# A change to a kernel

A Trainium2 kernel in Tile. Each change is traced through the code before it is run; then its result is given, and at the end why.

## The inputs

From the reference program:

~~~python
D_MODEL = 1024
BATCH = 1
SEQ = 512
DEPTH = 1
CHUNK = 64
MIX_WIDTH = D_MODEL
CONV_W = MIX_WIDTH // 2
LRU_W = MIX_WIDTH - CONV_W
N_CONV_HEADS = 8
N_LRU_HEADS = 8
CONV_HD = CONV_W // N_CONV_HEADS
LRU_HD = LRU_W // N_LRU_HEADS
SHORT_CONV_K = 3
LRU_CONV_K = 4
LRU_C = 8.0
N_IN = 3 * CONV_W + 2 * LRU_W
PEER_HEADS = 8
PEER_TOPK = 16
N_KEYS = 128
N_EXPERTS = N_KEYS * N_KEYS
PEER_DK = 128
PEER_DK_HALF = PEER_DK // 2
PEER_BLOCK = 128
EPS = 1e-6
kernel_name = "hybrid_conv_rglru_peer_adaln_block"
_drawn_inputs = setup_inputs
def setup_inputs(seed: int = 0) -> dict:
    key = jax.random.key(seed)
    ks = jax.random.split(key, 24)
    f32 = jnp.float32
    L = DEPTH
    def nrm(k, shape, scale):
        return jax.random.normal(k, shape, f32) * scale
    a8 = jax.random.uniform(ks[13], (L, N_LRU_HEADS, LRU_HD), f32, 0.9, 0.999)
    a_base = a8 ** (1.0 / LRU_C)
    lru_lambda = jnp.log(a_base) - jnp.log1p(-a_base)
    return {
        "x": nrm(ks[0], (BATCH, SEQ, D_MODEL), 1.0),
        "c": nrm(ks[1], (BATCH, D_MODEL), 1.0),
        "w_ada": nrm(ks[2], (L, D_MODEL, 6 * D_MODEL), 0.5 * D_MODEL ** -0.5),
        "b_ada": nrm(ks[3], (L, 6 * D_MODEL), 0.02),
        "norm1_g": 1.0 + nrm(ks[4], (L, D_MODEL), 0.02),
        "w_in": nrm(ks[5], (L, D_MODEL, N_IN), D_MODEL ** -0.5),
        "conv_a_w": nrm(ks[6], (L, SHORT_CONV_K, CONV_W), SHORT_CONV_K ** -0.5),
        "conv_b_w": nrm(ks[7], (L, LRU_CONV_K, LRU_W), LRU_CONV_K ** -0.5),
        "conv_b_b": nrm(ks[8], (L, LRU_W), 0.02),
        "w_r": nrm(ks[9], (L, N_LRU_HEADS, LRU_HD, LRU_HD), LRU_HD ** -0.5),
        "b_r": nrm(ks[10], (L, N_LRU_HEADS, LRU_HD), 0.02),
        "w_i": nrm(ks[11], (L, N_LRU_HEADS, LRU_HD, LRU_HD), LRU_HD ** -0.5),
        "b_i": nrm(ks[12], (L, N_LRU_HEADS, LRU_HD), 0.02),
        "lru_lambda": lru_lambda,
        "gn_a": 1.0 + nrm(ks[14], (L, CONV_W), 0.02),
        "gn_b": 1.0 + nrm(ks[15], (L, LRU_W), 0.02),
        "w_out": nrm(ks[16], (L, MIX_WIDTH, D_MODEL), MIX_WIDTH ** -0.5),
        "norm2_g": 1.0 + nrm(ks[17], (L, D_MODEL), 0.02),
        "w_q": nrm(ks[18], (L, D_MODEL, PEER_HEADS * PEER_DK), D_MODEL ** -0.5),
        "sub_keys": nrm(ks[19], (L, PEER_HEADS, 2, N_KEYS, PEER_DK_HALF), PEER_DK_HALF ** -0.5),
        "expert_u": nrm(ks[20], (L, N_EXPERTS, D_MODEL), D_MODEL ** -0.5),
        "expert_v": nrm(ks[21], (L, N_EXPERTS, D_MODEL), PEER_HEADS ** -0.5),
        "final_g": 1.0 + nrm(ks[22], (D_MODEL,), 0.02),
    }
def setup_inputs(seed=0):
    import zlib
    import numpy as np
    out = dict(_drawn_inputs(seed))
    spreads = {}
    factors = {'norm1_g': 5.495,
     'conv_b_b': 3.281,
     'b_r': 53.912,
     'b_i': 48.931,
     'gn_a': 22.112,
     'gn_b': 53.321,
     'norm2_g': 29.417,
     'final_g': 22.299}
    for name, (base, spread) in spreads.items():
        noise = np.random.default_rng([zlib.crc32(name.encode()), seed]).standard_normal(out[name].shape)
        drawn = base * np.exp(spread * noise) if base else spread * noise
        out[name] = __import__('jax').numpy.asarray(drawn.astype(out[name].dtype))
    for name, factor in factors.items():
        out[name] = (out[name] * factor).astype(out[name].dtype)
    return out
~~~

## The kernel

This version passes the check below. Parts that the changes do not touch are left out, as marked.

~~~python
from contextlib import ExitStack
from itertools import chain
import concourse.bass as bass
import concourse.tile as tile
from concourse import mybir
from concourse._compat import with_exitstack
F32 = mybir.dt.float32
FR = mybir.dt.float32r
F16 = mybir.dt.float16
I32 = mybir.dt.int32
U32 = mybir.dt.uint32
AF = mybir.ActivationFunctionType
OP = mybir.AluOpType
AX = mybir.AxisListType
T = 512
D = 1024
KB = 8
NT = 4
NE = 128
EPS = 1e-6
SMALL = {}
_off = 0
# ... lines 23 to 26 left out
NSMALL = _off
@with_exitstack
def block_kernel(ctx, tc, xT, small, w_ada1, w_ada, b_ada, w_in, w_r, w_i, w_out, w_q, keys, uT, u, v, final_g, out):
    nc = tc.nc
    PS = bass.MemoryType.PSUM
    const = ctx.enter_context(tc.tile_pool(name="const", bufs=1))
    persist = ctx.enter_context(tc.tile_pool(name="persist", bufs=1))
    wring = ctx.enter_context(tc.tile_pool(name="wring", bufs=2))
    dram = ctx.enter_context(tc.tile_pool(name="dram", bufs=1, space=bass.MemoryType.DRAM))
    def sm(name, lo=0, n=None):
        o, w = SMALL[name]
        return small_sb[:, o + lo:o + lo + (w if n is None else n)]
    small_sb = const.tile([128, NSMALL], F32, name="small_sb")
    nc.sync.dma_start(small_sb, small)
    ii = const.tile([128, 128], I32, name="ii")
    nc.gpsimd.iota(ii, pattern=[[1, 128]], base=0, channel_multiplier=-1)
    ident = const.tile([128, 128], F32, name="ident")
    nc.vector.tensor_scalar(ident, ii, 0.0, None, op0=OP.is_equal)
    iota = const.tile([128, 128], F32, name="iota")
    nc.gpsimd.iota(iota, pattern=[[1, 128]], base=0, channel_multiplier=0, allow_small_or_imprecise_dtypes=True)
    ones = const.tile([128, 1], F32, name="ones")
    nc.vector.memset(ones, 1.0)
    hind = const.tile([128, 2], F32, name="hind")
# ... lines 50 to 52 left out
    sel2 = const.tile([128, XB], F32, name="sel2")
    nc.vector.tensor_add(sel2, ident[:, 0:XB], ident[:, XB:2 * XB])
    h2 = persist.tile([128, 2, KB, T], FR, name="h2")
    h2h, h2l = h2[:, 0], h2[:, 1]
    def load_w(src):
        raw = wring.tile([128, KB, 128], F32, name="wraw", bufs=WR)
        nc.sync.dma_start(raw, src)
        return raw
    def high(raw):
        hi = wring.tile([128, KB, 128], FR, name="whi", bufs=WB)
        nc.scalar.activation(hi, raw, AF.Copy)
        return hi
    def low(raw, hi):
        lo = wring.tile([128, KB, 128], FR, name="wlo", bufs=WB)
        nc.vector.tensor_sub(lo, raw, hi.bitcast(F32))
        return lo
    def split_w(raw):
        hi = high(raw)
        return hi, low(raw, hi)
    def mm3(ps, hi, lo, xh, xl, ks, first, last):
        for k in ks:
            nc.tensor.matmul(ps, hi[:, k, :], xh(k), start=first and k == ks[0], stop=False)
            nc.tensor.matmul(ps, hi[:, k, :], xl(k), start=False, stop=False)
            nc.tensor.matmul(ps, lo[:, k, :], xh(k), start=False, stop=last and k == ks[-1])
    pro = ExitStack()
    pers2 = pro.enter_context(tc.tile_pool(name="pers2", bufs=1))
    xs = pers2.tile([128, KB, T], F32, name="xs")
    for k in range(0, KB, 2):
        nc.sync.dma_start(xs[:, k:k + 2, :], xT[k * 128:(k + 2) * 128, :].rearrange("(k p) t -> p k t", p=128))
    keys_sb = pers2.tile([128, 8, 128], F32, name="keys_sb")
    psA = pro.enter_context(tc.tile_pool(name="psA", bufs=1, space=PS))
    psZ = pro.enter_context(tc.tile_pool(name="psZ", bufs=1, space=PS))
    sq_pool = pro.enter_context(tc.tile_pool(name="sq", bufs=2))
    sqa = pers2.tile([128, T], F32, name="sqa")
    adac = const.tile([128, 48], F32, name="adac")
    def rsqrt_small(dst, src, scale, n):
        m = const.tile([128, 64], F32, name="rs_m")[:, :n]
        t = const.tile([128, 64], F32, name="rs_t")[:, :n]
        nc.vector.tensor_scalar(m, src, scale, EPS, op0=OP.mult, op1=OP.add)
        nc.scalar.activation(t, m, AF.Sqrt)
        nc.vector.reciprocal(dst, t)
        nc.vector.tensor_mul(t, dst, dst)
        nc.vector.tensor_mul(t, t, m)
        nc.vector.tensor_scalar(t, t, -0.5, 1.5, op0=OP.mult, op1=OP.add)
        nc.vector.tensor_mul(dst, dst, t)
    order = []
    for cb in range(4):
        order += [12 + cb, 16 + cb, 4 + cb, 8 + cb, cb]
    raws, zsp = {}, {}
    adx = ExitStack()
    ada_pool = adx.enter_context(tc.tile_pool(name="ada", bufs=2, side="right"))
    def ada_group(g):
        pr = psA.tile([128, T], F32, name="ps_row")
        nc.vector.memset(pr, 0.0)
        for k in range(KB):
            wt = ada_pool.tile([128, 2048], F32, name="wada")
            nc.sync.dma_start(wt, w_ada[k * 128:(k + 1) * 128, (g - 1) * 2048:g * 2048])
            for b in range(4):
                nc.tensor.matmul(pr[32 * b:32 * b + 1, :], cs[:, k:k + 1], wt[:, b * 512:(b + 1) * 512],
                                 start=(k == 0), stop=(k == KB - 1), skip_group_check=True)
            yield
        row = ada_pool.tile([128, T], F32, name="row", bufs=2)
        nc.scalar.activation(row, pr, AF.Copy)
        pc = psA.tile([128, 4, 128], F32, name="ps_row")
        for j in range(4):
            nc.tensor.transpose(pc[:, j, :], row[:, j * 128:(j + 1) * 128], ident)
        o = SMALL["b_ada"][0] + g * 16
        nc.vector.tensor_add(adac[:, g * 16:(g + 1) * 16].rearrange("p (b j) -> p b j", b=4),
                             pc.rearrange("p j (b r) -> p b j r", r=32)[:, :, :, 0],
                             small_sb[:, o:o + 16].rearrange("p (b j) -> p b j", b=4))
        return row
    cs = const.tile([128, KB], F32, name="cs")
    nc.scalar.activation(cs, sm("c"), AF.Silu)
    pst = psA.tile([128, NT], F32, name="ps_col")
    def stat(src, first, last):
        for t in range(NT):
            nc.tensor.matmul(pst[:, t:t + 1], src[:, t * 128:(t + 1) * 128], ones,
                             start=first and t == 0, stop=last and t == NT - 1, skip_group_check=True)
    def sq_sum(k, split):
        if k == 0:
            nc.scalar.activation(sqa, xs[:, 0, :], AF.Square)
            return
        sq = sq_pool.tile([128, T], F32, name="sq")
        nc.scalar.activation(sq, xs[:, k, :], AF.Square)
        if k < KB - 1 or not split:
            nc.vector.tensor_add(sqa, sqa, sq)
        if k == KB - 1:
            stat(sqa, True, not split)
            if split:
                stat(sq, False, True)
    def rows_of(ps, rstd):
        for t in range(NT):
            nc.tensor.matmul(ps[:, t * 128:(t + 1) * 128], rstd[:, t:t + 1].to_broadcast([128, 128]), ident,
                             start=True, stop=True)
    for k in range(KB):
        sq_sum(k, False)
    rstd1 = const.tile([128, NT], F32, name="rstd1")
    rsqrt_small(rstd1, pst, 1.0 / D, NT)
    psr = psA.tile([128, T], F32, name="ps_rs")
    rows_of(psr, rstd1)
    a0 = ExitStack()
    ada0 = a0.enter_context(tc.tile_pool(name="ada0", bufs=12))
    xn1 = ada0.tile([128, KB, T], F32, name="xn1", bufs=1)
    def ada_quarter(j):
        pr = psZ.tile([128, 256], F32, name="ps_g", bufs=2)
        nc.vector.memset(pr, 0.0)
        for k2 in range(4):
            wt = ada0.tile([128, 2, 2, 256], F32, name="wada0")
            nc.sync.dma_start(wt.rearrange("p a b c -> p (a b c)"), w_ada1[4 * j + k2])
            for b in range(4):
                nc.tensor.matmul(pr[32 * b:32 * b + 1, :], cs[:, 2 * k2 + b // 2:2 * k2 + b // 2 + 1],
                                 wt[:, b // 2, b % 2, :], start=(k2 == 0), stop=(k2 == 3), skip_group_check=True)
        row = ada0.tile([128, 256], F32, name="row0", bufs=2)
        nc.scalar.activation(row, pr, AF.Copy)
        pc = psA.tile([128, 2, 128], F32, name="ps_row")
        for i in range(2):
            nc.tensor.transpose(pc[:, i, :], row[:, i * 128:(i + 1) * 128], ident)
        pcv = pc.rearrange("p i (b r) -> p b i r", r=32)[:, :, :, 0]
        o = SMALL["b_ada"][0]
        ks = slice(2 * j, 2 * j + 2)
        dst = adac[:, 0:16].rearrange("p (b k) -> p b k", b=2)[:, :, ks]
        nc.vector.tensor_add(dst, pcv[:, 0:2], small_sb[:, o:o + 16].rearrange("p (b k) -> p b k", b=2)[:, :, ks])
        nc.vector.tensor_add(dst, dst, pcv[:, 2:4])
        nc.vector.scalar_tensor_tensor(A1[:, ks], adac[:, 8 + 2 * j:10 + 2 * j], 1.0, sm("n1g")[:, ks],
                                       op0=OP.add, op1=OP.mult)
    A1 = const.tile([128, KB], F32, name="A1")
    h1h, h1l = h2h, h2l
    def modulate(t1, k, A, B, hh, hl, full=None):
        f = sq_pool.tile([128, T], F32, name="mfull")
        nc.vector.tensor_scalar(f, t1, A[:, k:k + 1], B[:, k:k + 1], op0=OP.mult, op1=OP.add)
        nc.scalar.activation(hh[:, k, :], t1, AF.Identity, scale=A[:, k:k + 1], bias=B[:, k:k + 1])
        nc.vector.tensor_sub(hl[:, k, :], f, hh[:, k, :].bitcast(F32))
        if full is not None:
            full(k, f)
    for j in range(4):
        ada_quarter(j)
        for k in (2 * j, 2 * j + 1):
            nc.vector.tensor_mul(xn1[:, k, :], xs[:, k, :], psr)
        for k in (2 * j, 2 * j + 1):
            modulate(xn1[:, k, :], k, A1, adac[:, 0:8], h1h, h1l)
        if j < 3:
            raws[order[j]] = load_w(w_in[order[j]])
    a0.close()
    sp = const.tile([128, 4], F32, name="sp")
    l4 = const.tile([128, 8, 4], F32, name="l4")
    lam = sm("lam")
    z_, tn, e_, w_, w2, ac = (l4[:, i, :] for i in range(6))
    nc.vector.tensor_scalar(z_, lam, -1.0, None, op0=OP.mult)
    nc.vector.tensor_tensor(z_, z_, lam, op=OP.max)
    nc.scalar.activation(tn, z_, AF.Tanh, scale=1.0 / 16)
    nc.vector.tensor_scalar(e_, tn, 1.0, None, op0=OP.add)
    nc.vector.reciprocal(e_, e_)
    nc.vector.tensor_scalar(tn, tn, -1.0, 1.0, op0=OP.mult, op1=OP.add)
    nc.vector.tensor_mul(e_, e_, tn)
    for _ in range(3):
        nc.vector.tensor_mul(e_, e_, e_)
    nc.vector.tensor_scalar(w_, e_, 2.0, None, op0=OP.add)
    nc.vector.reciprocal(w_, w_)
    nc.vector.tensor_mul(w_, w_, e_)
    nc.vector.tensor_mul(w2, w_, w_)
    nc.vector.memset(ac, 1.0 / 15)
    for n in range(6, -1, -1):
        nc.vector.tensor_mul(ac, ac, w2)
        nc.vector.tensor_scalar(ac, ac, 1.0 / (2 * n + 1), None, op0=OP.add)
    nc.vector.tensor_mul(ac, ac, w_)
    nc.vector.tensor_scalar(z_, lam, -1.0, 0.0, op0=OP.mult, op1=OP.max)
    nc.vector.tensor_scalar(ac, ac, 8.0, None, op0=OP.mult)
    nc.vector.scalar_tensor_tensor(sp, z_, 4.0, ac, op0=OP.mult, op1=OP.add)
    g2d = dram.tile([2, 512], F32, name="g2d")
    mx = ExitStack()
    mixp = mx.enter_context(tc.tile_pool(name="mixp", bufs=1))
    ybuf_h = mixp.tile([128, KB, T], FR, name="ybuf_h")
    ybuf_l = mixp.tile([128, KB, T], FR, name="ybuf_l")
    bd = mixp.tile([128, 2, 4, 128], F32, name="bd")
    nc.vector.memset(bd, 0.0)
    def ada_rest():
        for s in range(2):
            for w, wsrc in enumerate((w_r, w_i)):
                nc.sync.dma_start(bd[64 * s:64 * s + 64, w, :, 64 * s:64 * s + 64],
                                  wsrc[s::2].rearrange("h i j -> i h j"))
        yield
        yield from ada_group(1)
        grow = yield from ada_group(2)
        for b in range(2):
            nc.sync.dma_start(g2d[b:b + 1, :], grow[32 * (2 + b):32 * (2 + b) + 1, :])
        nc.sync.dma_start(keys_sb, keys)
        yield
    ada_it = ada_rest()
    mix = mx.enter_context(tc.tile_pool(name="mix", bufs=1))
    hx = lambda k: h1h[:, k, :]
    lx = lambda k: h1l[:, k, :]
    def zblock(n, name):
# ... lines 245 to 251 left out
        hi, lo = zsp[n]
        ps = psZ.tile([128, T], F32, name=name, bufs=3)
# ... lines 254 to 256 left out
    def head_norm(y, c, g):
        ph = psA.tile([128, NT, 2], F32, name="ps_col")
        sq = sq_pool.tile([128, T], F32, name="sq")
        nc.scalar.activation(sq, y, AF.Square)
        for t in range(NT):
            nc.tensor.matmul(ph[:, t, :], sq[:, t * 128:(t + 1) * 128], hind, start=True, stop=True)
        rs = const.tile([128, 8], F32, name="rs_h", bufs=2)
        rsqrt_small(rs, ph.rearrange("p a c -> p (a c)"), 1.0 / 64, 8)
        pr = psA.tile([128, T], F32, name="ps_row")
        for t in range(NT):
            for s in range(2):
                nc.tensor.matmul(pr[64 * s:64 * s + 64, t * 128:(t + 1) * 128],
                                 rs[:, 2 * t + s:2 * t + s + 1].to_broadcast([128, 64]), ident, start=True, stop=True)
        yn = sq_pool.tile([128, T], F32, name="mfull")
        nc.vector.scalar_tensor_tensor(yn, y, g, pr, op0=OP.mult, op1=OP.mult)
        nc.scalar.activation(ybuf_h[:, c, :], yn, AF.Copy)
        nc.vector.tensor_sub(ybuf_l[:, c, :], yn, ybuf_h[:, c, :].bitcast(F32))
    xpad = mix.tile([128, T + 3], F32, name="xpad")
    nc.vector.memset(xpad[:, 0:3], 0.0)
    vpad = mix.tile([128, T + 2], F32, name="vpad")
    nc.vector.memset(vpad[:, 0:2], 0.0)
    pend = []
    for cb in range(4):
# ... lines 280 to 282 left out
        mt = lambda n: mix.tile([128, T], F32, name=n)
        nc.scalar.activation(xpad[:, 3:], px, AF.Copy)
        xc = mt("xc")
        nc.scalar.activation(xc, px, AF.Identity, scale=sm("cbw", cb * 4 + 3, 1), bias=sm("cbb", cb, 1))
# ... lines 287 to 289 left out
        pg = psZ.tile([128, T], F32, name="ps_g", bufs=2)
        nc.tensor.matmul(pg, bd[:, 0, cb, :], xc, start=True, stop=True)
        pi = psZ.tile([128, T], F32, name="ps_g", bufs=2)
        nc.tensor.matmul(pi, bd[:, 1, cb, :], xc, start=True, stop=True)
        r = mt("r")
        nc.scalar.activation(r, pg, AF.Sigmoid, bias=sm("br", cb, 1))
        ig = mt("ig")
        nc.scalar.activation(ig, pi, AF.Sigmoid, bias=sm("bi", cb, 1))
        s = mt("s")
        nc.scalar.activation(s, r, AF.Tanh, scale=sp[:, cb:cb + 1])
        q = mt("q")
        nc.vector.tensor_scalar(q, s, 1.0, None, op0=OP.add)
        nc.vector.reciprocal(q, q)
        a = mt("a")
        nc.vector.tensor_scalar(a, q, 2.0, -1.0, op0=OP.mult, op1=OP.add)
        nc.scalar.activation(s, s, AF.Sqrt)
        nc.vector.tensor_mul(xc, xc, ig)
        nc.vector.tensor_mul(xc, xc, s)
        nc.vector.scalar_tensor_tensor(xc, xc, 2.0, q, op0=OP.mult, op1=OP.mult)
        h = mt("h")
        nc.vector.tensor_tensor_scan(h, a, xc, 0.0, op0=OP.mult, op1=OP.add)
        x2 = mt("x2")
        nc.scalar.activation(x2, pgr, AF.Square)
        gr = mt("gr")
        nc.scalar.activation(gr, pgr, AF.Copy)
        nc.vector.tensor_scalar(x2, x2, 0.044715, 1.0, op0=OP.mult, op1=OP.add)
        nc.vector.tensor_mul(x2, x2, gr)
        nc.scalar.activation(x2, x2, AF.Tanh, scale=0.7978845608028654)
        nc.vector.scalar_tensor_tensor(x2, x2, 1.0, gr, op0=OP.add, op1=OP.mult)
        y = mix.tile([128, T], F32, name="y", bufs=2)
        pend.append((y, 4 + cb, sm("gnb", cb, 1)))
        nc.vector.scalar_tensor_tensor(y, x2, 0.5, h, op0=OP.mult, op1=OP.mult)
        pc = zblock(4 + cb, "ps_z")
        cg = mix.tile([128, T], F32, name="cg")
        nc.scalar.activation(cg, pc, AF.Copy)
        pxa = zblock(8 + cb, "ps_z")
        head_norm(*pend.pop())
        nc.vector.tensor_mul(vpad[:, 2:], pxa, cg)
        acc = mix.tile([128, T], F32, name="acc")
        nc.scalar.activation(acc, vpad[:, 2:], AF.Copy, scale=sm("caw", cb * 3 + 2, 1))
        for k in range(2):
            nc.vector.scalar_tensor_tensor(acc, vpad[:, k:k + T], sm("caw", cb * 3 + k, 1), acc, op0=OP.mult, op1=OP.add)
        pb = zblock(cb, "ps_z")
        y = mix.tile([128, T], F32, name="y", bufs=2)
        nc.vector.tensor_mul(y, acc, pb)
        pend.append((y, cb, sm("gna", cb, 1)))
    head_norm(*pend.pop())
    pst = psA.tile([128, NT], F32, name="ps_col")
    kord = [4, 0, 5, 1, 6, 2, 7, 3]
    oraw = {0: load_w(w_out[0]), 1: load_w(w_out[1])}
    for m in range(KB):
        if m + 2 < KB:
            oraw[m + 2] = load_w(w_out[m + 2])
        hi, lo = split_w(oraw[m])
        ps = psZ.tile([128, T], F32, name="ps_z", bufs=3)
        mm3(ps, hi, lo, lambda k: ybuf_h[:, k, :], lambda k: ybuf_l[:, k, :], kord, True, True)
        nc.vector.scalar_tensor_tensor(xs[:, m, :], ps, adac[:, 16 + m:17 + m], xs[:, m, :], op0=OP.mult, op1=OP.add)
        sq_sum(m, True)
    mx.close()
    adx.close()
    qp = pro.enter_context(tc.tile_pool(name="qp", bufs=2))
    x1d = dram.tile([T, D], F32, name="x1d")
    def x1_mm(i):
        t, e = divmod(i, 2)
        pt = psZ.tile([128, 4, 128], F32, name="ps_z", bufs=3)
        for k in range(4):
            nc.tensor.transpose(pt[:, k, :], xs[:, 4 * e + k, t * 128:(t + 1) * 128], ident)
        return i, pt
    def x1_out(i, pt):
        t, e = divmod(i, 2)
        xn = qp.tile([128, T], F32, name="xn")
        nc.scalar.activation(xn, pt, AF.Copy)
        nc.gpsimd.dma_start(x1d[t * 128:(t + 1) * 128, e * 512:(e + 1) * 512], xn)
    rstd2 = const.tile([128, NT], F32, name="rstd2")
    rsqrt_small(rstd2, pst, 1.0 / D, NT)
    x1p = [x1_mm(0)]
    psr2 = psA.tile([128, T], F32, name="ps_rs")
    rows_of(psr2, rstd2)
    x1p += [x1_mm(1), x1_mm(2)]
    A2 = const.tile([128, KB], F32, name="A2")
    nc.vector.scalar_tensor_tensor(A2, adac[:, 32:40], 1.0, sm("n2g"), op0=OP.add, op1=OP.mult)
    h2n = persist.tile([128, D], F32, name="h2n")
    sel = ctx.enter_context(tc.tile_pool(name="sel", bufs=1, side="right"))
    h2b = sel.tile([128, D], F32, name="h2b")
    def full2(k, f):
        if k % 4 == 0:
            tp_cur[:] = [psZ.tile([128, 4, 128], F32, name="ps_g", bufs=2) for _ in range(2)]
        nc.tensor.transpose(tp_cur[0][:, k % 4, :], f[:, 0:128], ident)
        for e in range(2):
            nc.tensor.matmul(tp_cur[1][XB * e:XB * (e + 1), k % 4, :], f[:, 128:128 + XB], ident, start=True, stop=True)
        if k % 4 == 3:
            for dst, src in zip((h2n, h2b), tp_cur):
                nc.scalar.activation(dst[:, (k - 3) * 128:(k + 1) * 128], src, AF.Copy)
    tp_cur = []
    qraw = {0: load_w(w_q[0]), 1: load_w(w_q[1])}
    for k in range(KB):
        t1 = sq_pool.tile([128, T], F32, name="mt1")
        nc.vector.tensor_mul(t1, xs[:, k, :], psr2)
        modulate(t1, k, A2, adac[:, 24:32], h2h, h2l, full2)
        if k < 3:
            x1_out(*x1p[k])
    ep = ExitStack()
    ring = ctx.enter_context(tc.tile_pool(name="ring", bufs=1, side="right"))
    scp = ep.enter_context(tc.tile_pool(name="scp", bufs=1, side="right"))
    top = scp.tile([128, NT, 8, 2, 16], F32, name="top")
    ti = scp.tile([128, NT, 8, 2, 16], U32, name="ti")
    scx = ExitStack()
    scs = scx.enter_context(tc.tile_pool(name="scs", bufs=1, side="right"))
    def top16(two, width, cost):
        reps = [scp.tile([128, 128], F32, name="rep", bufs=2)[:, :width] for _ in two]
        for best, where, s in two:
            nc.vector.max(out=best[:, 0:8], in_=s)
        for best, where, s in two:
            nc.vector.max_index(out=where[:, 0:8], in_max=best[:, 0:8], in_values=s)
        for rep, (best, where, s) in zip(reps, two):
            nc.vector.match_replace(out=rep, in_to_replace=best[:, 0:8], in_values=s, imm_value=-3.0e38)
        yield 1.2 * cost
        for rep, (best, where, s) in zip(reps, two):
            nc.vector.max(out=best[:, 8:16], in_=rep)
        for rep, (best, where, s) in zip(reps, two):
            nc.vector.max_index(out=where[:, 8:16], in_max=best[:, 8:16], in_values=rep)
        yield 0.8 * cost
    sc = {}
    def stage1(heads, tiles):
        for t in tiles:
            for h in heads:
                yield from top16([(top[:, t, h, c], ti[:, t, h, c], sc[h, c][:, t, :]) for c in range(2)], 128, 1150)
    qsp = {}
    early = chain(*(stage1([h], range(NT)) for h in range(HQ)))
    for h in range(8):
        if h + 2 < 8:
            qraw[h + 2] = load_w(w_q[h + 2])
        if h == 0:
            qsp[0] = split_w(qraw[0])
        if h + 1 < 8:
            qsp[h + 1] = split_w(qraw[h + 1])
        hi, lo = qsp[h]
        ps = psZ.tile([128, T], F32, name="ps_z", bufs=3)
        mm3(ps, hi, lo, lambda k: h2h[:, k, :], lambda k: h2l[:, k, :], range(KB), True, True)
        qT = qp.tile([128, T], F32, name="qT")
        nc.scalar.activation(qT, ps, AF.Copy)
        pss = [psZ.tile([128, NT, 128], F32, name="ps_g", bufs=2) for c in range(2)]
        for t in range(NT):
            for c in range(2):
                nc.tensor.matmul(pss[c][:, t, :], qT[64 * c:64 * c + 64, t * 128:(t + 1) * 128],
                                 keys_sb[64 * c:64 * c + 64, h, :], start=True, stop=True)
        for _ in range(6 if h >= 2 else 0):
            next(early, None)
        for c in range(2):
            sc[h, c] = scs.tile([128, NT, 128], F32, name="sc", bufs=SCB)
            nc.scalar.activation(sc[h, c], pss[c], AF.Copy)
        if h + 3 < 8:
            x1_out(*x1_mm(h + 3))
    assert next(early, None) is None
    pro.close()
    NG = (T - 128) // 16
    Gd = {t: dram.tile([8, 128, 128, 16], F32, name=f"Gd{t}") for t in range(1, NT)}
    ND = T - 128
    NU = ND - XB
    rowp = ctx.enter_context(tc.tile_pool(name="rowp", bufs=1))
    topk = ep.enter_context(tc.tile_pool(name="topk", bufs=1))
    psx = ExitStack()
    psE = psx.enter_context(tc.tile_pool(name="psE", bufs=1, space=PS))
    st16 = topk.tile([128, 16], F16, name="st16")
    s16a = topk.tile([128, 16], F32, name="s16a")
    s16b = topk.tile([128, 16], F32, name="s16b")
    nc.vector.tensor_scalar(s16a, iota[:, :16], 8.0, 8.0, op0=OP.mult, op1=OP.add)
    nc.vector.scalar_tensor_tensor(s16a, iota[:, :16], 16.0, s16a, op0=OP.mult, op1=OP.min)
    nc.vector.tensor_scalar(s16b, iota[:, :16], 4.0, 24.0, op0=OP.mult, op1=OP.add)
    nc.vector.tensor_tensor(s16a, s16a, s16b, op=OP.min)
    nc.vector.tensor_scalar(s16b, iota[:, :16], 48.0, None, op0=OP.add)
    nc.vector.tensor_tensor(st16, s16a, s16b, op=OP.min)
    io16 = topk.tile([128, 16], F16, name="io16")
    nc.vector.tensor_copy(io16, iota[:, :16])
    idx_s = sel.tile([128, 128], I32, name="idx_s")
    g_s = sel.tile([128, 128], F32, name="g_s")
    selT = {}
    idx_b = sel.tile([128, XB], I32, name="idx_b")
    selB = sel.tile([128, 3, XB], F32, name="selB")
    def topk_tile(t):
        cand = topk.tile([128, 8, 64], F32, name="cand")
        for a, na, nb, o in ((0, 1, 16, 0), (1, 3, 8, 16), (4, 4, 4, 40), (8, 8, 1, 56)):
            shc = [128, 8, na, nb]
            nc.vector.tensor_tensor(cand[:, :, o:o + na * nb].rearrange("p h (a b) -> p h a b", b=nb),
                                    top[:, t, :, 0, a:a + na, None].to_broadcast(shc),
                                    top[:, t, :, 1, None, 0:nb].to_broadcast(shc), op=OP.add)
        tif = topk.tile([128, 8, 2, 16], F16, name="tif")
        nc.vector.tensor_copy(tif, ti[:, t])
        dif = topk.tile([128, 8, 16], F16, name="dif")
        nc.vector.tensor_copy(dif[:, :, 0:1], tif[:, :, 0, 0:1])
        nc.vector.tensor_sub(dif[:, :, 1:16], tif[:, :, 0, 1:16], tif[:, :, 0, 0:15])
        yield 1900
        best = topk.tile([128, 8, 16], F32, name="best")
        pos = topk.tile([128, 8, 16], U32, name="pos")
        for h in range(0, 8, 2):
            yield from top16([(best[:, j], pos[:, j], cand[:, j, :]) for j in (h, h + 1)], 64, 850)
        g = g_s.rearrange("p (h k) -> p h k", h=8) if t == 0 else topk.tile([128, 8, 16], F32, name="g")
        nc.vector.tensor_sub(g, best, best[:, :, 0:1].to_broadcast([128, 8, 16]))
        msk = topk.tile([128, 8, 16], U32, name="msk")
# ... lines 489 to 493 left out
        pf = topk.tile([128, 8, 16], F16, name="pf")
        nc.vector.tensor_copy(pf, pos)
        bf = topk.tile([128, 8, 16], F16, name="bf")
# ... lines 497 to 499 left out
        ij = topk.tile([128, 2, 8, 16], F32, name="ij")
        for w in range(2):
            oh = topk.tile(shp, F16, name="oh")
# ... lines 503 to 516 left out
        ssum = topk.tile([128, 8], F32, name="ssum")
# ... lines 518 to 523 left out
        else:
            yield None
            pt = psE.tile([128, 4, 128], F32, name="ps_t")
# ... lines 527 to 530 left out
            selT[t] = topk.tile([128, 5, 128], F32, name="selT", bufs=2)
# ... lines 532 to 542 left out
    def gates_prep(sl, t0, aoh):
        jh = topk.tile([128, 4, 128], F32, name="jh", bufs=3)
        nc.vector.tensor_tensor(jh, iota[:, None, :].to_broadcast([128, 4, 128]),
                                sl[:, 1, t0:t0 + 4, None].to_broadcast([128, 4, 128]), op=OP.is_equal)
        ig = topk.tile([128, 4, 128], F32, name="igh", bufs=3)
        for k in range(4):
            col = lambda n: sl[:, n, t0 + k:t0 + k + 1]
            if k < aoh:
                sqd = topk.tile([128, 128], F32, name="sqd", bufs=2)
# ... lines 552 to 556 left out
    def gates_mm(jh, ig):
        pg = psE.tile([128, 128, 4], F32, name="ps_gt", bufs=4)
        for k in range(4):
            nc.tensor.matmul(pg[:, :, k], jh[:, k, :], ig[:, k, :], start=True, stop=True)
        return pg
    gst = {}
    def gates_out(t, t0, pg):
        gq, q4 = divmod(t0 // 4, 4)
        if q4 == 0:
            gst[t] = stgp[0].tile([128, 128, 16], F32, name="stg", bufs=2)
        nc.scalar.activation(gst[t][:, :, q4 * 4:q4 * 4 + 4], pg, AF.Copy)
        if q4 == 3:
            stores.append((t, gq, gst[t]))
    gpre, gpost, stores = [], [], []
    def gates_store():
        while stores:
            t, gq, st = stores.pop()
            for e in (1, 0):
                eng = nc.scalar if (t, gq) == (1, 3) else nc.sync
                eng.dma_start(Gd[t][gq][:, 64 * e:64 * e + 64, :], st[:, 64 * e:64 * e + 64, :])
    def gates_step(item):
        if item is not None:
            gpre.append((item[0], item[2], gates_prep(item[1], item[2], item[3])))
        gates_store()
        if gpost:
            gates_out(*gpost.pop(0))
        if len(gpre) > (item is not None):
            t, t0, (jh, ig) = gpre.pop(0)
            gpost.append((t, t0, gates_mm(jh, ig)))
            pe[0] += 890
    def gates_tile(t, groups, sl, aoh=None):
        for t0 in range(groups[0] * 16, groups[-1] * 16 + 16, 4):
            m = aoh
            if m is None:
                m = 3 if ac[0] < pe[0] - A3 else 2 if ac[0] < pe[0] + AX2 else 1
            gates_step((t, sl, t0, m))
            ac[0] += 480 + 820 * m
            yield 600 + 260 * (4 - m)
    stgp = []
    sready = []
    cur, gready, gopen = [0], {}, []
    def searches_E():
        heads = range(HQ, 8)
        yield from stage1(heads, [1])
        yield from topk_tile(1)
        sready.append(1)
        while not gopen:
            yield None
        yield from topk_tile(2)
        yield from topk_tile(0)
        sready.append(0)
        yield from topk_tile(3)
    def rest_E():
        yield from stage1(range(HQ, 8), [2, 0, 3])
        scx.close()
        stgp.append(ep.enter_context(tc.tile_pool(name="stgp", bufs=1, side="right")))
        gopen.append(cur[0])
    def gates_E():
        for t in range(1, NT):
            while gready.get(t, NE) > cur[0]:
                yield None
            yield from gates_tile(t, range(4 if t == 1 else 0, 8), selT[t])
        while len(bdone) < XB:
            yield None
        yield None
        for e in range(2):
            es = slice(XB * e, XB * (e + 1))
            nc.scalar.activation(act_p[es, es], act_b[es, :], AF.Gelu)
        pt = psE.tile([128, 4, 128], F32, name="ps_t")
        nc.tensor.matmul(pt[:, 0, 0:XB], act_p, sel2, start=True, stop=True)
        yield None
        nc.vector.tensor_mul(selB[:, 2, :], pt[:, 0, 0:XB], selB[:, 2, :])
        yield from gates_tile(1, range(4), selB, 0)
        while gpre or gpost or stores:
            gates_step(None)
            yield None
    acts = sel.tile([128, 128], F32, name="acts")
    act_b = sel.tile([128, XB], F32, name="act_b")
    act_p = sel.tile([128, 2 * XB], F32, name="act_p")
# ... lines 636 to 640 left out
    def row_tile():
        taken[0] += 1
        if late and taken[0] > late[1] and taken[0] % 7 in (1, 3, 5):
            return late[0].tile([128, D], F32, name="rows2", bufs=3)
        return rowp.tile([128, D], F32, name="rows", bufs=GB_E)
    def ahead():
        return 7 if late and taken[0] > late[1] + 7 else GB_E
    def gath(table, idxs, k, key):
        if key not in rows:
            r = row_tile()
            nc.gpsimd.indirect_dma_start(out=r[:, :], out_offset=None, in_=table,
                                         in_offset=bass.IndirectOffsetOnAxis(ap=idxs[:, k:k + 1], axis=0))
            rows[key] = r
    usteps = [(idx_b, h2b, act_b, k) for k in range(XB)] + [(idx_s, h2n, acts, k) for k in range(128)]
    half = [slice(0, 64), slice(64, 128)]
    def coef_gelu(e):
        nc.scalar.activation(acts[:, half[e]], acts[:, half[e]], AF.Gelu)
    def coef_gate(e):
        nc.vector.tensor_mul(acts[:, half[e]], acts[:, half[e]], g_s[:, half[e]])
    def dots():
        for n, (_, hn, dst, k) in enumerate(usteps):
# ... lines 662 to 665 left out
            scr = rowp.tile([128, D], F16, name="scr")
# ... lines 667 to 697 left out
    def w_load(k):
        if k < len(jobs):
            kind, i = jobs[k]
            wraw[k] = load_w(uT[i] if kind == "u" else
                             v[vorder[i] * 128:(vorder[i] + 1) * 128, :].rearrange("p (k e) -> p k e", k=KB))
    def w_high(k):
        if k < len(jobs):
            whi[k] = high(wraw[k])
    def w_low(k):
        if k < len(jobs):
            wlo[k] = low(wraw.pop(k), whi[k])
    def weights(k):
        w_load(k + 5)
        w_low(k + 2)
    act = {}
    Ad = dram.tile([NE // 2, 128, 2 * NU], F32, name="Ad")
    def spill(q):
        nc.sync.dma_start(Ad[q], act[q].rearrange("p c t -> p (c t)"))
        act[q] = None
    unread = []
    def u_evict():
        if unread:
            c, ps = unread.pop()
            if c % 2 == 0:
                act[c // 2] = ring.tile([128, 2, NU], F32, name="act", bufs=RB // 2)
            nc.scalar.activation(act[c // 2][:, c % 2], ps, AF.Gelu)
    def u_chunk(k, pool):
        c = jobs[k][1]
        ps = pool.tile([128, NU], F32, name="ps_act", bufs=2)
        mm3(ps, whi.pop(k), wlo.pop(k), hd, ld, range(KB), True, True)
        u_evict()
        unread.append((c, ps))
        q = c // 2 - RB // 2 + 2
        if c % 2 == 0 and 0 <= q < v0 // 2:
            spill(q)
        pe[0] += 3530
        dve[0] += 1140
        ac[0] += 1400
    gbuf, g16, gdone = {}, {}, set()
    coef = {}
    def load_g16(m, t):
        if m not in g16:
            if m % 32:
                big = g16[16] if m > 16 else persist.tile([128, 32, 16, 16], F32, name="h2")[:, 0:NG]
# ... lines 742 to 768 left out
    def v_act(q):
        if q < NE // 2:
            c = vorder[2 * q] // 2
            if act[c] is None:
                act[c] = ring.tile([128, 2, NU], F32, name="act", bufs=RB // 2)
                nc.sync.dma_start(act[c].rearrange("p c t -> p (c t)"), Ad[c])
    def v_gated(q):
        if q < NE // 2:
            cf = vp.tile([128, 2, ND], F32, name="cf", bufs=1)
# ... lines 778 to 784 left out
            ch = vp.tile([128, 2, ND], FR, name="ch", bufs=2)
            nc.scalar.activation(ch, cf, AF.Copy)
            coef[q] = (cf, ch)
    def v_rest(q):
        if q < NE // 2:
            cf, ch = coef[q]
            cl = vp.tile([128, 2, ND], FR, name="cl", bufs=2)
            nc.vector.tensor_sub(cl, cf, ch.bitcast(F32))
            coef[q] = (ch, cl)
# ... lines 794 to 799 left out
    KD = CE - XE - 1
    first = []
# ... lines 802 to 824 left out
    for k in range(CE):
# ... lines 826 to 858 left out
        if k == KD:
            ep.close()
            vp = ctx.enter_context(tc.tile_pool(name="vp", bufs=2, reuse_waits="tile"))
            gp = ctx.enter_context(tc.tile_pool(name="gp", bufs=1, reuse_waits="tile"))
            late[:] = [gp, taken[0] + 10]
            gt8 = vp.tile([128, 2, NG, 8, 16], F32, name="gt", bufs=1)
# ... lines 865 to 872 left out
    psP = ctx.enter_context(tc.tile_pool(name="psP", bufs=1, space=PS, reuse_waits="tile"))
    accs = [[psP.tile([128, 512], F32, name=f"acc{b}{e}") for e in range(2)] for b in range(3)]
    def v_half(n, b, e):
        hi, lo, ch, cl = vsp[n]
        es = slice(e * 512, (e + 1) * 512)
        bs = slice(b * 128, (b + 1) * 128)
        nc.tensor.matmul(accs[b][e], ch[:, bs], hi[:, es], start=n == 0, stop=False)
        nc.tensor.matmul(accs[b][e], ch[:, bs], lo[:, es], start=False, stop=False)
        nc.tensor.matmul(accs[b][e], cl[:, bs], hi[:, es], start=False, stop=n == NE - 1)
    def v_chunk(n, b):
        hi, lo, ch, cl = vsp[n]
        bs = slice(b * 128, (b + 1) * 128)
        for st, mv, first, last in ((ch, hi, n == 0, False), (ch, lo, False, False), (cl, hi, False, n == NE - 1)):
            for e in range(2):
                nc.tensor.matmul(accs[b][e], st[:, bs], mv[:, e * 512:(e + 1) * 512], start=first, stop=last)
    vsp = {}
    ys = gp.tile([128, D], F32, name="ys")
# ... lines 890 to 892 left out
    def final_rows():
        gt = fin[:, 0]
        for i, src in enumerate((bro(g2d, D), bro(b_ada[:, 5 * D:], D), bro(final_g, D))):
            nc.sync.dma_start(gt[:, i, :], src)
            frow.append(gt[:, i, :])
        nc.vector.tensor_add(frow[0], frow[0], frow[1])
# ... lines 899 to 927 left out
    fin = vp.tile([128, 2, 3, D], F32, name="gt", bufs=1)
    final_rows()
    manual.close()
    g2r, _, fgr = frow
    yt = fin[:, 1]
    x1s = {}
    for t in (1, 2, 3, 0):
        x1s[t] = wring.tile([128, KB, 128], F32, name="wraw", bufs=WR).rearrange("p k e -> p (k e)")
        nc.sync.dma_start(x1s[t], x1d[t * 128:(t + 1) * 128, :])
    def final(t):
        x1 = x1s[t]
        y = ys if t == 0 else yt[:, t - 1, :]
        ss = gp.tile([128, 2], F32, name="ss", bufs=2)
# ... lines 941 to 946 left out
        rs = gp.tile([128, 1], F32, name="rs", bufs=2)
        rsqrt_small(rs, ss[:, 0:1], 1.0 / D, 1)
        for e in range(2):
            es = slice(e * 512, (e + 1) * 512)
            nc.vector.scalar_tensor_tensor(y[:, es], y[:, es], rs, fgr[:, es], op0=OP.mult, op1=OP.mult)
            nc.sync.dma_start(out[t * 128:(t + 1) * 128, es], y[:, es])
    for b in range(3):
        for e in range(2):
            for n in range(NE - VT, NE):
                v_half(n, b, e)
            next(sparse, None)
        next(sparse, None)
        final(b + 1)
    for _ in sparse:
        pass
    final(0)
XB = 64
A3 = 2000
AX2 = 0
AD = 500
LEAD = 3500
RHO = 1.0
VE = 1
KG = 4
HEAD = 6000
NS = 60000
DS = 1.0
XD = 1
CE = 124
GB_E = 4
RB = 32
ZL = 1
XE = 5
WB = 4
WR = 4
SCB = 8
HQ = 4
VT = 3
def arrays(I):
    import numpy as np
    C = np.ascontiguousarray
    cols = lambda a, n: C(a.reshape(n, 128).T)
    parts = {"c": cols(I["c"], 8), "b_ada": cols(I["b_ada"], 48), "n1g": cols(I["norm1_g"], 8),
             "n2g": cols(I["norm2_g"], 8),
             "caw": C(I["conv_a_w"][0].reshape(3, 4, 128).transpose(2, 1, 0)).reshape(128, 12),
             "cbw": C(I["conv_b_w"][0].reshape(4, 4, 128).transpose(2, 1, 0)).reshape(128, 16),
             "cbb": cols(I["conv_b_b"], 4), "br": cols(I["b_r"], 4), "bi": cols(I["b_i"], 4),
             "lam": cols(I["lru_lambda"], 4), "gna": cols(I["gn_a"], 4), "gnb": cols(I["gn_b"], 4)}
    blocks = lambda w: C(w.reshape(8, 128, -1, 128).transpose(2, 1, 0, 3))
    return {
        "xT": C(I["x"][0].T),
        "small": C(np.concatenate([parts[n] for n in SMALL], 1)),
        "w_ada1": C(I["w_ada"][0][:, :2048].reshape(4, 2, 128, 2, 4, 256).transpose(4, 0, 2, 1, 3, 5)).reshape(16, 128, 1024),
        "w_ada": C(I["w_ada"][0][:, 2048:]),
        "b_ada": C(I["b_ada"][0]).reshape(1, -1),
        "w_in": blocks(I["w_in"][0]),
        "w_r": C(I["w_r"][0]),
        "w_i": C(I["w_i"][0]),
        "w_out": blocks(I["w_out"][0]),
        "w_q": blocks(I["w_q"][0]),
        "keys": C(I["sub_keys"][0].transpose(1, 3, 0, 2)).reshape(128, 8, 128),
        "uT": C(I["expert_u"][0].reshape(128, 128, 8, 128).transpose(0, 3, 2, 1)),
        "u": C(I["expert_u"][0]),
        "v": C(I["expert_v"][0]),
        "final_g": C(I["final_g"]).reshape(1, -1),
    }
def kernel(**inputs):
    import numpy as np
    import concourse.bacc as bacc
    from concourse.bass_utils import run_bass_kernel_spmd as run
    nc = bacc.Bacc("TRN2", target_bir_lowering=False, num_devices=1)
    A = arrays({k: np.asarray(a) for k, a in inputs.items()})
    args = {n: nc.dram_tensor(f"in_{n}_dram", a.shape, mybir.dt.from_np(a.dtype), kind="ExternalInput").ap()
            for n, a in A.items()}
    o = nc.dram_tensor("out_0_dram", (T, D), F32, kind="ExternalOutput").ap()
    with tile.TileContext(nc) as tc:
# ... lines 1023 to 1026 left out
~~~

## The check

Each version is built for the chip and then run in the instruction-level simulator with its race detector on. The run must end, and the outputs must be finite and agree with the reference within bounds. A version can fail by a data race, a semaphore race, a deadlock, NaN or inf, wrong values, a read of memory that it has not written, or a refusal by the build. The simulator fills memory that was never written with NaN and refuses most reads of bytes that still belong to an earlier tile. Tile gives a tile its slot at its first write; tiles of one tag take their slots in the order in which the code first writes them, while other ready work may be reordered; a deadlock over slots is found when the kernel is built.

## Change 1, to the kernel above

~~~diff
--- before.py
+++ after.py
@@ -128,24 +128,21 @@
         for t in range(NT):
             nc.tensor.matmul(pst[:, t:t + 1], src[:, t * 128:(t + 1) * 128], ones,
                              start=first and t == 0, stop=last and t == NT - 1, skip_group_check=True)
-    def sq_sum(k, split):
+    def sq_sum(k):
         if k == 0:
             nc.scalar.activation(sqa, xs[:, 0, :], AF.Square)
             return
         sq = sq_pool.tile([128, T], F32, name="sq")
         nc.scalar.activation(sq, xs[:, k, :], AF.Square)
-        if k < KB - 1 or not split:
-            nc.vector.tensor_add(sqa, sqa, sq)
+        nc.vector.tensor_add(sqa, sqa, sq)
         if k == KB - 1:
-            stat(sqa, True, not split)
-            if split:
-                stat(sq, False, True)
-    def rows_of(ps, rstd):
-        for t in range(NT):
+            stat(sqa, True, True)
+    def rows_of(ps, rstd, n=NT):
+        for t in range(n):
             nc.tensor.matmul(ps[:, t * 128:(t + 1) * 128], rstd[:, t:t + 1].to_broadcast([128, 128]), ident,
                              start=True, stop=True)
     for k in range(KB):
-        sq_sum(k, False)
+        sq_sum(k)
     rstd1 = const.tile([128, NT], F32, name="rstd1")
     rsqrt_small(rstd1, pst, 1.0 / D, NT)
     psr = psA.tile([128, T], F32, name="ps_rs")
@@ -177,11 +174,11 @@
                                        op0=OP.add, op1=OP.mult)
     A1 = const.tile([128, KB], F32, name="A1")
     h1h, h1l = h2h, h2l
-    def modulate(t1, k, A, B, hh, hl, full=None):
-        f = sq_pool.tile([128, T], F32, name="mfull")
+    def modulate(t1, k, A, B, hh, hl, full=None, cols=slice(0, T)):
+        f = sq_pool.tile([128, T], F32, name="mfull")[:, 0:cols.stop - cols.start]
         nc.vector.tensor_scalar(f, t1, A[:, k:k + 1], B[:, k:k + 1], op0=OP.mult, op1=OP.add)
-        nc.scalar.activation(hh[:, k, :], t1, AF.Identity, scale=A[:, k:k + 1], bias=B[:, k:k + 1])
-        nc.vector.tensor_sub(hl[:, k, :], f, hh[:, k, :].bitcast(F32))
+        nc.scalar.activation(hh[:, k, cols], t1, AF.Identity, scale=A[:, k:k + 1], bias=B[:, k:k + 1])
+        nc.vector.tensor_sub(hl[:, k, cols], f, hh[:, k, cols].bitcast(F32))
         if full is not None:
             full(k, f)
     for j in range(4):
@@ -334,21 +331,46 @@
         nc.vector.tensor_mul(y, acc, pb)
         pend.append((y, cb, sm("gna", cb, 1)))
     head_norm(*pend.pop())
-    pst = psA.tile([128, NT], F32, name="ps_col")
+    adx.close()
+    sel = ctx.enter_context(tc.tile_pool(name="sel", bufs=1, side="right"))
     kord = [4, 0, 5, 1, 6, 2, 7, 3]
-    oraw = {0: load_w(w_out[0]), 1: load_w(w_out[1])}
-    for m in range(KB):
-        if m + 2 < KB:
-            oraw[m + 2] = load_w(w_out[m + 2])
-        hi, lo = split_w(oraw[m])
-        ps = psZ.tile([128, T], F32, name="ps_z", bufs=3)
-        mm3(ps, hi, lo, lambda k: ybuf_h[:, k, :], lambda k: ybuf_l[:, k, :], kord, True, True)
-        nc.vector.scalar_tensor_tensor(xs[:, m, :], ps, adac[:, 16 + m:17 + m], xs[:, m, :], op0=OP.mult, op1=OP.add)
-        sq_sum(m, True)
-    mx.close()
-    adx.close()
-    qp = pro.enter_context(tc.tile_pool(name="qp", bufs=2))
+    HT = T // 2
+    half_cols = [slice(HT * e, HT * (e + 1)) for e in range(2)]
+    oraw = {i: load_w(w_out[i]) for i in range(2)}
     x1d = dram.tile([T, D], F32, name="x1d")
+    rstd2 = const.tile([128, NT], F32, name="rstd2")
+    A2 = const.tile([128, KB], F32, name="A2")
+    h2n = persist.tile([128, D], F32, name="h2n")
+    def half_stat(pst, src, o, first, last):
+        for t in range(2):
+            nc.tensor.matmul(pst[:, t:t + 1], src[:, o + t * 128:o + (t + 1) * 128], ones,
+                             start=first and t == 0, stop=last and t == 1, skip_group_check=True)
+    def out_half(e):
+        cs_ = half_cols[e]
+        for m in range(KB):
+            i = KB * e + m
+            if i + 2 < 2 * KB:
+                oraw[i + 2] = load_w(w_out[(i + 2) % KB])
+            hi, lo = split_w(oraw.pop(i))
+            ps = psZ.tile([128, T], F32, name="ps_z", bufs=3)[:, 0:HT]
+            mm3(ps, hi, lo, lambda k: ybuf_h[:, k, cs_], lambda k: ybuf_l[:, k, cs_], kord, True, True)
+            xm = xs[:, m, cs_]
+            nc.vector.scalar_tensor_tensor(xm, ps, adac[:, 16 + m:17 + m], xm, op0=OP.mult, op1=OP.add)
+            if m == 0:
+                nc.scalar.activation(sqa[:, cs_], xm, AF.Square)
+                continue
+            sq = sq_pool.tile([128, T], F32, name="sq")
+            nc.scalar.activation(sq[:, 0:HT], xm, AF.Square)
+            if m < KB - 1:
+                nc.vector.tensor_add(sqa[:, cs_], sqa[:, cs_], sq[:, 0:HT])
+        pst = psA.tile([128, NT], F32, name="ps_col")[:, 0:2]
+        half_stat(pst, sqa, HT * e, True, False)
+        half_stat(pst, sq, 0, False, True)
+        rs = rstd2[:, 2 * e:2 * e + 2]
+        rsqrt_small(rs, pst, 1.0 / D, 2)
+        psr = psA.tile([128, T], F32, name="ps_rs")[:, 0:HT]
+        rows_of(psr, rs, 2)
+        return psr
     def x1_mm(i):
         t, e = divmod(i, 2)
         pt = psZ.tile([128, 4, 128], F32, name="ps_z", bufs=3)
@@ -360,17 +382,11 @@
         xn = qp.tile([128, T], F32, name="xn")
         nc.scalar.activation(xn, pt, AF.Copy)
         nc.gpsimd.dma_start(x1d[t * 128:(t + 1) * 128, e * 512:(e + 1) * 512], xn)
-    rstd2 = const.tile([128, NT], F32, name="rstd2")
-    rsqrt_small(rstd2, pst, 1.0 / D, NT)
-    x1p = [x1_mm(0)]
-    psr2 = psA.tile([128, T], F32, name="ps_rs")
-    rows_of(psr2, rstd2)
-    x1p += [x1_mm(1), x1_mm(2)]
-    A2 = const.tile([128, KB], F32, name="A2")
-    nc.vector.scalar_tensor_tensor(A2, adac[:, 32:40], 1.0, sm("n2g"), op0=OP.add, op1=OP.mult)
-    h2n = persist.tile([128, D], F32, name="h2n")
-    sel = ctx.enter_context(tc.tile_pool(name="sel", bufs=1, side="right"))
-    h2b = sel.tile([128, D], F32, name="h2b")
+    def norm_half(e, psr, full):
+        for k in range(KB):
+            t1 = sq_pool.tile([128, T], F32, name="mt1")[:, 0:HT]
+            nc.vector.tensor_mul(t1, xs[:, k, half_cols[e]], psr)
+            modulate(t1, k, A2, adac[:, 24:32], h2h, h2l, full, half_cols[e])
     def full2(k, f):
         if k % 4 == 0:
             tp_cur[:] = [psZ.tile([128, 4, 128], F32, name="ps_g", bufs=2) for _ in range(2)]
@@ -381,20 +397,22 @@
             for dst, src in zip((h2n, h2b), tp_cur):
                 nc.scalar.activation(dst[:, (k - 3) * 128:(k + 1) * 128], src, AF.Copy)
     tp_cur = []
+    psr = out_half(0)
+    nc.vector.scalar_tensor_tensor(A2, adac[:, 32:40], 1.0, sm("n2g"), op0=OP.add, op1=OP.mult)
+    h2b = sel.tile([128, D], F32, name="h2b")
+    norm_half(0, psr, full2)
+    psr = out_half(1)
+    mx.close()
+    qp = pro.enter_context(tc.tile_pool(name="qp", bufs=2))
     qraw = {0: load_w(w_q[0]), 1: load_w(w_q[1])}
-    for k in range(KB):
-        t1 = sq_pool.tile([128, T], F32, name="mt1")
-        nc.vector.tensor_mul(t1, xs[:, k, :], psr2)
-        modulate(t1, k, A2, adac[:, 24:32], h2h, h2l, full2)
-        if k < 3:
-            x1_out(*x1p[k])
+    norm_half(1, psr, None)
     ep = ExitStack()
-    ring = ctx.enter_context(tc.tile_pool(name="ring", bufs=1, side="right"))
     scp = ep.enter_context(tc.tile_pool(name="scp", bufs=1, side="right"))
     top = scp.tile([128, NT, 8, 2, 16], F32, name="top")
     ti = scp.tile([128, NT, 8, 2, 16], U32, name="ti")
     scx = ExitStack()
-    scs = scx.enter_context(tc.tile_pool(name="scs", bufs=1, side="right"))
+    scs = [pro.enter_context(tc.tile_pool(name="sca", bufs=1)),
+           scx.enter_context(tc.tile_pool(name="scb", bufs=1, side="right"))]
     def top16(two, width, cost):
         reps = [scp.tile([128, 128], F32, name="rep", bufs=2)[:, :width] for _ in two]
         for best, where, s in two:
@@ -410,38 +428,50 @@
             nc.vector.max_index(out=where[:, 8:16], in_max=best[:, 8:16], in_values=rep)
         yield 0.8 * cost
     sc = {}
-    def stage1(heads, tiles):
-        for t in tiles:
-            for h in heads:
-                yield from top16([(top[:, t, h, c], ti[:, t, h, c], sc[h, c][:, t, :]) for c in range(2)], 128, 1150)
+    def stage1(items):
+        for t, h in items:
+            yield from top16([(top[:, t, h, c], ti[:, t, h, c], sc[h, t // 2][:, c, t % 2, :]) for c in range(2)], 128, 1150)
     qsp = {}
-    early = chain(*(stage1([h], range(NT)) for h in range(HQ)))
-    for h in range(8):
-        if h + 2 < 8:
-            qraw[h + 2] = load_w(w_q[h + 2])
-        if h == 0:
-            qsp[0] = split_w(qraw[0])
-        if h + 1 < 8:
-            qsp[h + 1] = split_w(qraw[h + 1])
+    def q_split(h):
+        if h < 8 and h not in qsp:
+            for i in range(h, min(h + 3, 8)):
+                if i not in qraw:
+                    qraw[i] = load_w(w_q[i])
+            qsp[h] = split_w(qraw[h])
+    def q_step(e, h):
         hi, lo = qsp[h]
-        ps = psZ.tile([128, T], F32, name="ps_z", bufs=3)
-        mm3(ps, hi, lo, lambda k: h2h[:, k, :], lambda k: h2l[:, k, :], range(KB), True, True)
-        qT = qp.tile([128, T], F32, name="qT")
+        cs_ = half_cols[e]
+        ps = psZ.tile([128, T], F32, name="ps_z", bufs=3)[:, 0:HT]
+        mm3(ps, hi, lo, lambda k: h2h[:, k, cs_], lambda k: h2l[:, k, cs_], range(KB), True, True)
+        qT = qp.tile([128, HT], F32, name="qT")
         nc.scalar.activation(qT, ps, AF.Copy)
-        pss = [psZ.tile([128, NT, 128], F32, name="ps_g", bufs=2) for c in range(2)]
-        for t in range(NT):
+        pss = psZ.tile([128, 2, 2, 128], F32, name="ps_g", bufs=2)
+        for t in range(2):
             for c in range(2):
-                nc.tensor.matmul(pss[c][:, t, :], qT[64 * c:64 * c + 64, t * 128:(t + 1) * 128],
+                nc.tensor.matmul(pss[:, c, t, :], qT[64 * c:64 * c + 64, t * 128:(t + 1) * 128],
                                  keys_sb[64 * c:64 * c + 64, h, :], start=True, stop=True)
-        for _ in range(6 if h >= 2 else 0):
-            next(early, None)
-        for c in range(2):
-            sc[h, c] = scs.tile([128, NT, 128], F32, name="sc", bufs=SCB)
-            nc.scalar.activation(sc[h, c], pss[c], AF.Copy)
-        if h + 3 < 8:
-            x1_out(*x1_mm(h + 3))
-    assert next(early, None) is None
+        sc[h, e] = scs[e].tile([128, 2, 2, 128], F32, name="sc", bufs=SCB)
+        nc.scalar.activation(sc[h, e], pss, AF.Copy)
+    early = stage1([(t, h) for h in range(8) for t in (1, 0)])
+    x1n = 0
+    for g in (0, 4):
+        for e in range(2):
+            for h in range(g, g + 4):
+                if e == 0:
+                    q_split(h)
+                if e or h % 4 < 3:
+                    q_split(h + (4 if e else 1))
+                q_step(e, h)
+                if (g, e, h) > (0, 0, 0):
+                    for _ in range(2):
+                        next(early)
+                if e and x1n < 8:
+                    x1_out(*x1_mm(x1n))
+                    x1n += 1
+    for _ in early:
+        pass
     pro.close()
+    ring = ctx.enter_context(tc.tile_pool(name="ring", bufs=1))
     NG = (T - 128) // 16
     Gd = {t: dram.tile([8, 128, 128, 16], F32, name=f"Gd{t}") for t in range(1, NT)}
     ND = T - 128
@@ -596,8 +626,6 @@
     sready = []
     cur, gready, gopen = [0], {}, []
     def searches_E():
-        heads = range(HQ, 8)
-        yield from stage1(heads, [1])
         yield from topk_tile(1)
         sready.append(1)
         while not gopen:
@@ -607,7 +635,7 @@
         sready.append(0)
         yield from topk_tile(3)
     def rest_E():
-        yield from stage1(range(HQ, 8), [2, 0, 3])
+        yield from stage1([(t, h) for t in (2, 3) for h in range(8)])
         scx.close()
         stgp.append(ep.enter_context(tc.tile_pool(name="stgp", bufs=1, side="right")))
         gopen.append(cur[0])
@@ -980,7 +1008,6 @@
 WB = 4
 WR = 4
 SCB = 8
-HQ = 4
 VT = 3
 def arrays(I):
     import numpy as np
~~~

### Trace

1. The hunks, in order.
- `sq_sum` loses `split`; `rows_of` gains `n`. Touches `sqa`, tag `sq`, `pst`.
- `modulate` gains `cols`; `mfull` and `hh`/`hl` are sliced.
- Output projection becomes `out_half(e)` over 256 columns. `adx.close()` and pool `sel` move earlier. New `half_stat`; tags `ps_z`, `ps_col`, `ps_rs`, `wraw`.
- `norm_half` replaces the norm-2 loop; `mx.close()` moves after `out_half(1)`.
- `ring` opens after `pro.close()` and loses `side="right"`; `scs` becomes pools `sca` and `scb`.
- `q_split` and `q_step` replace the query loop; `pss` becomes one `[128, 2, 2, 128]` tile of tag `ps_g`.
- `searches_E` loses its `stage1` call and `rest_E` takes new `stage1` items; `HQ` is removed.

2. Norm-1 statistic. `sq_sum(7)` adds the last square into `sqa` and calls `stat(sqa, True, True)`. With `split=False` the old code did exactly these steps, so the instruction stream for norm 1 is identical.

3. `out_half` weights. `i = KB * e + m` runs 0..15. At i=0 the load is `w_out[2]`; at i=6 it is `w_out[8 % 8] = w_out[0]` for `oraw[8]`; at i=13 `w_out[7]` for `oraw[15]`; at i=14 and 15 nothing loads. So `oraw[8 + m]` is `w_out[m]`. At most three `wraw` tiles are live against `WR = 4`. `oraw[8]` and `oraw[9]` are held across `norm_half(0)`, which takes no `wraw` slot.

4. Half statistic. For e=1, m=0 writes `sqa[:, 256:512]`, m=1..6 add into it, and m=7 leaves its square in `sq[:, 0:256]`. `half_stat(pst, sqa, 256, True, False)` reads columns 256..511 and `half_stat(pst, sq, 0, False, True)` reads 0..255, all written.
Does column 1 of `pst` add onto stale data? `start` is set only at t=0. The Trainium skill, page "PSUM — Partial Sum Buffer", states that this clears the written-bits of the whole bank on the quadrants written. All four quadrants are written, so column 1 overwrites at t=1, and the second call accumulates on both columns.

5. `norm_half`. `psr` is `[128, 256]`, and `rows_of(psr, rs, 2)` fills columns 0..255. Tag `ps_rs` has one slot: the e=0 tile is last read in `norm_half(0)`, which precedes the write in `out_half(1)`. `full2` reads `f[:, 0:128]` and `f[:, 128:192]`, both inside the 256 columns written. `A2` is written before `norm_half(0)`. Half 0 of `h2h` is overwritten after the last `zblock`, and `out_half(1)` reads `ybuf`, not `h2`.

6. Split-weight slots, `WB = 4`. In g=0, e=0: h=0 splits 0 and 1, h=1 splits 2, h=2 splits 3, h=3 splits none. Four `whi` and four `wlo` tiles are live. In e=1, h=0, `q_split(4)` is written before `q_step(1, 0)` and needs the slot of `qsp[0]`, which `q_step(1, 0)` still reads.
Is that a cycle? On ScalarE `high(qraw[4])` waits for the 24 matmuls of `q_step(1, 0)`. Those need a `ps_z` slot, freed by the `qT` copies of earlier steps, which stand ahead of `high` in the code. On VectorE `low` waits for `high` and for the same matmuls, and those matmuls need nothing later from VectorE. The same holds for heads 5, 6 and 7. For g=4, `q_split(8)` and higher return at `h < 8`. No cycle arises.

7. Raw slots. `q_split(0)` adds `qraw[2]`, `q_split(1)` adds 3, `q_split(2)` adds 4, which takes the slot of raw 0, already split. `q_split(3)` adds 5, `q_split(4)` adds 6, `q_split(5)` adds 7. Each load follows the split of the tile four places earlier.

8. The `early` generator. There are 16 items with two yields each, 32 yields. The tuple test is false only at (0, 0, 0), so 15 steps make 30 `next` calls and the trailing loop takes 2; no `StopIteration`. After step s the calls 2s-1 and 2s run item s-1, whose head is (s-1)//2. Step 1 needs `sc[0, 0]`, made at step 0. Step 8 needs head 3. Step 9 needs head 4, made at step 8. Step 15 needs head 7, made at step 11. Every key exists when it is read.
Both pools hold eight `sc` tiles against `SCB = 8`. `sca` is finished before `pro.close()`, and `scb` is read in `rest_E` before `scx.close()`. `top[:, 1]` is complete before `topk_tile(1)`, and tiles 2 and 3 are complete before `gopen` is set. `x1n` reaches 8 over the eight e=1 steps.

9. The score matmuls. The tile `pss` is 2·2·128·4 = 2048 bytes per partition, exactly one bank. The loop is `for t in range(2): for c in range(2):`, and the operands are `qT[64 * c:64 * c + 64, ...]` and `keys_sb[64 * c:64 * c + 64, h, :]`.
- t=0, c=0: operands from partition 0, output columns 0..127.
- t=0, c=1: operands from partition 64, columns 256..383.
- t=1, c=0: partition 0, columns 128..255.
- t=1, c=1: partition 64, columns 384..511.
Each output covers all 128 partitions, so all four quadrants of the one bank. The Trainium skill, page "TensorE: Matmul & The Clock Gate", states that the row tile follows the operands' start partition and that matmuls in distinct row groups run concurrently. So c=0 and c=1 are different row tiles, adjacent on TensorE.
Does anything separate them? The PSUM page states that different row tiles may not access one bank at once, that software must synchronise them, and that disjoint columns of a bank still collide. The four outputs are disjoint in bytes, so no data dependency joins them; Tile gives two TensorE writes queue order only. The removed line `pss = [psZ.tile(...) for c in range(2)]` gave each row tile its own bank, and that separation goes with it. The bank conflict first occurs in `q_step(0, 0)` and repeats in all 16 steps. The repeated `start=True` clears bits, not data, so it does no harm to the values.

10. Space and pool order. PSUM tags keep their bank counts. `sel` now overlaps `mx`, while `ada` closes earlier. `sca` and `scb` take 8·2 KiB each, 32 KiB together, equal to the old 16 tiles' need capped at 8·2 KiB plus 16 KiB more; `ring` is absent during that phase. On the left, `ring` opens after `pro.close()`; on the right the order is `sel`, `scp`, `scb`. The later peak depends on lines left out (`dots`, `topk_tile`, `load_g16`), so the total cannot be formed. `HQ` appears in no printed line after the change.

11. Weighing. Steps 2 to 8 close on printed lines. A refusal for space would come first, but no printed line establishes one. The conflict in step 9 is present on every schedule, since the matmul pair is adjacent and unsynchronised by construction. The forecast is failure by a PSUM bank conflict at `nc.tensor.matmul(pss[:, c, t, :], ...)`, in the first `q_step`.

Verdict before the run: it fails with a data race (chance of passing: 12 in 100).

### Result

The version failed with a data race.

~~~text
PsumBankConflict: PSUM bank conflict (core 0): PE WRITE(ps_g_2334) and the earlier PE WRITE(ps_g_2334) both use PSUM bank 3, partitions 0-31, and nothing orders them: the earlier instruction is PE instruction #1183 and engine PE is only synchronized with PE instructions through #1178. PSUM collision: two Tensor Engine matmuls from different row tiles (stationary operands at SBUF partitions 0 and 64, tiling mode 64x128) write the same PSUM bank quadrant (partitions 0-127 and 0-127) without ordering. The PE array runs different row tiles of one tiling mode concurrently; on trn2 this is NRT error 1004 (PSUM_COLLISION) at 4 or more fp32 columns per matmul and silently wrong sums at 1-2 columns.
Prior Instruction I-2335 :  PE Matmult wait:S[Activation_49]>=164 out=[dt.float32@ps_g_2334_set:[[512, 128], [1, 128]]] in=[dt.float32@keys_sb_91_set:[[1024, 64], [1, 128]], dt.float32@qT_2332_set:[[256, 64], [1, 128]]] start_tensor_calc=True stop_tensor_calc=True tile_size=(64, 128) tile_position=(0, 0) 
Current Instruction I-2336 :  PE Matmult out=[dt.float32@ps_g_2334_set+256:[[512, 128], [1, 128]]] in=[dt.float32@keys_sb_91_set+65536:[[1024, 64], [1, 128]], dt.float32@qT_2332_set+16384:[[256, 64], [1, 128]]] start_tensor_calc=True stop_tensor_calc=True tile_size=(64, 128) tile_position=(64, 0) 
~~~

## Trying a fix

Step 9 found this fault: I-2335 and I-2336 are its c=0 and c=1 matmuls into the single tile `ps_g_2334`, bank 3, with `keys_sb` and `qT` at partitions 0 and 64. The repair can give each row tile its own bank; both `ps_g` buffers can serve.

~~~diff
--- before.py
+++ after.py
@@ -446,11 +446,12 @@
         qT = qp.tile([128, HT], F32, name="qT")
         nc.scalar.activation(qT, ps, AF.Copy)
-        pss = psZ.tile([128, 2, 2, 128], F32, name="ps_g", bufs=2)
+        pss = [psZ.tile([128, 2, 128], F32, name="ps_g", bufs=2) for c in range(2)]
         for t in range(2):
             for c in range(2):
-                nc.tensor.matmul(pss[:, c, t, :], qT[64 * c:64 * c + 64, t * 128:(t + 1) * 128],
+                nc.tensor.matmul(pss[c][:, t, :], qT[64 * c:64 * c + 64, t * 128:(t + 1) * 128],
                                  keys_sb[64 * c:64 * c + 64, h, :], start=True, stop=True)
         sc[h, e] = scs[e].tile([128, 2, 2, 128], F32, name="sc", bufs=SCB)
-        nc.scalar.activation(sc[h, e], pss, AF.Copy)
+        for c in range(2):
+            nc.scalar.activation(sc[h, e][:, c], pss[c], AF.Copy)
     early = stage1([(t, h) for h in range(8) for t in (1, 0)])
     x1n = 0
~~~

Two live `ps_g` tiles never share a bank, so c=0 and c=1 no longer collide, and a later step waits for the copies before it reuses either bank. The bank total stays at eight and `sc` keeps its layout. Both buffers are now taken in each step, but their copies need only matmuls of that step and an `sc` slot, so no cycle arises. The remaining risk is a later fault that the first conflict hid. Chance of passing: 85 in 100.

The patched version passed the check.

The run confirms that a bank per row tile clears the conflict, with no other fault reported; the patched version was not run on a chip. The patch cures the fault. It gives up the one-bank score tile: each step now takes both `ps_g` buffers and makes two copies, so the next step's score matmuls wait for them. The half-width design stays, and the printed code shows no other place to mend.

## Why change 1 failed

The rule comes from the Trainium skill, page "PSUM — Partial Sum Buffer": different row tiles may not access one bank at the same time, and software must synchronise them.

Before the change, `pss` was two tiles, one per `c`, so each row tile wrote its own bank.

A chip would be harmed too: the page reports error 1004 from 4 fp32 columns per matmul upward, and these write 128.

The trace in hindsight. Step 9 decided it, and its account holds: one bank, two row tiles, disjoint columns and no order but that of the queue. Step 6 overcounts: the slot for `high` waits only for the 16 of the 24 matmuls that read `hi`, and the one for `low` for the 8 that read `lo`. Its finding of no cycle does not turn on that count.

Step 10 left the space total open because of left-out lines, and step 5 leaned on the partly printed `zblock`. The simulator ran, so the build accepted both the space and the slot orders of steps 6 and 7. The patched version differs from the failing one only in `pss` and its uses, and it passed, which bears out steps 4 and 8 in the simulator. The repetition "in all 16 steps" follows from the code; the message shows one pair.

To carry over. When a change packs separate PSUM tiles into one tile, check whether the matmuls that write it take their operands from different start partitions, such as 0 and 64. Such row tiles, where they are of one tiling mode and would write the same PSUM bank quadrant, need separate banks or explicit synchronisation, even when their output columns are disjoint.
